# A change to a kernel

A Trainium2 kernel in raw Bass. Each change is traced through the code before it is run; then its result is given, and at the end why.

## The inputs

From the reference program:

~~~python
D_MODEL = 1024
BATCH = 1
SEQ = 1024
DEPTH = 1
CHUNK = 64
D_MIX = D_MODEL
POOL_WIDTH = D_MIX // 2
POOL_WINDOWS = (2, 4, 8, 16)
POOL_GROUPS = len(POOL_WINDOWS)
POOL_CH = POOL_WIDTH // POOL_GROUPS
HEAD_DIM = 64
N_Q_HEADS = (D_MIX - POOL_WIDTH) // HEAD_DIM
N_KV_HEADS = 2
Q_PER_KV = N_Q_HEADS // N_KV_HEADS
WINDOW = 128
N_WIN_CHUNKS = WINDOW // CHUNK
D_FF = 4 * D_MODEL
Q_WIDTH = N_Q_HEADS * HEAD_DIM
KV_WIDTH = N_KV_HEADS * HEAD_DIM
IN_WIDTH = POOL_WIDTH + Q_WIDTH + 2 * KV_WIDTH
NORM_EPS = 1e-6
MASK_VALUE = -1e30
kernel_name = "hybrid_pool_swa_sink_alibi_trunk"
_drawn_inputs = setup_inputs
def setup_inputs(seed: int = 0) -> dict:
    key = jax.random.key(seed)
    ks = jax.random.split(key, 12)
    f32 = jnp.float32
    x = jax.random.normal(ks[0], (BATCH, SEQ, D_MODEL), f32)
    norm1_g = 1.0 + 0.05 * jax.random.normal(ks[1], (DEPTH, D_MODEL), f32)
    w_in = jax.random.normal(ks[2], (DEPTH, D_MODEL, IN_WIDTH), f32) * D_MODEL ** -0.5
    pool_w = jax.random.normal(ks[3], (DEPTH, POOL_GROUPS, POOL_CH, POOL_CH), f32) * POOL_CH ** -0.5
    pool_scale = 1.0 + 0.1 * jax.random.normal(ks[4], (DEPTH, POOL_WIDTH), f32)
    q_norm_g = 1.0 + 0.05 * jax.random.normal(ks[5], (DEPTH, HEAD_DIM), f32)
    k_norm_g = 1.0 + 0.05 * jax.random.normal(ks[6], (DEPTH, HEAD_DIM), f32)
    sinks = 0.5 * jax.random.normal(ks[7], (DEPTH, N_Q_HEADS), f32)
    w_out = jax.random.normal(ks[8], (DEPTH, D_MIX, D_MODEL), f32) * D_MIX ** -0.5
    norm2_g = 1.0 + 0.05 * jax.random.normal(ks[9], (DEPTH, D_MODEL), f32)
    w_up = jax.random.normal(ks[10], (DEPTH, D_MODEL, D_FF), f32) * D_MODEL ** -0.5
    w_down = jax.random.normal(ks[11], (DEPTH, D_FF, D_MODEL), f32) * D_FF ** -0.5
    return {"x": x, "norm1_g": norm1_g, "w_in": w_in, "pool_w": pool_w,
            "pool_scale": pool_scale, "q_norm_g": q_norm_g, "k_norm_g": k_norm_g,
            "sinks": sinks, "w_out": w_out, "norm2_g": norm2_g,
            "w_up": w_up, "w_down": w_down}
def setup_inputs(seed=0):
    import zlib
    import numpy as np
    out = dict(_drawn_inputs(seed))
    spreads = {}
    factors = {'q_norm_g': 7.525, 'k_norm_g': 7.373, 'sinks': 8.0}
    for name, (base, spread) in spreads.items():
        noise = np.random.default_rng([zlib.crc32(name.encode()), seed]).standard_normal(out[name].shape)
        drawn = base * np.exp(spread * noise) if base else spread * noise
        out[name] = __import__('jax').numpy.asarray(drawn.astype(out[name].dtype))
    for name, factor in factors.items():
        out[name] = (out[name] * factor).astype(out[name].dtype)
    return out
~~~

## The kernel

This version passes the check below. Parts that the changes do not touch are left out, as marked.

~~~python
import concourse.bass as bass
from concourse import mybir
from contextlib import ExitStack
F32 = mybir.dt.float32
F32R = mybir.dt.float32r
BF16 = mybir.dt.bfloat16
ALU = mybir.AluOpType
ACT = mybir.ActivationFunctionType
AX = mybir.AxisListType
P = 128
BANK = 512
HI, LO = 0, 1
def hybrid_trunk(nc, x, norm1_g, w_in, pool_w, pool_scale, q_norm_g, k_norm_g, sinks,
                 w_out, norm2_g, w_up, w_down, out):
    SEQ, D = x.shape[1], x.shape[2]
    IN_W = w_in.shape[2]
    GROUPS = pool_w.shape[1]
    POOL_W = pool_scale.shape[1]
    HD = q_norm_g.shape[1]
    NQ = sinks.shape[1]
    D_FF = w_up.shape[2]
    CHUNK = HD
    Q_W = NQ * HD
    KT = D // P
    NT = SEQ // P
    NCH = 2 * NT
    PAIRS = NQ // 2
    WINDOWS = [2 << g for g in range(GROUPS)]
    HALO = WINDOWS[-1]
    EPS = 1e-6
    MASK = -1e30
    FC = 4
    CH_FF = FC * P
    NC_FF = D_FF // CH_FF
# ... lines 35 to 42 left out
    with ExitStack() as ctx:
        def sem(name):
            return ctx.enter_context(nc.semaphore(name))
        act = ctx.enter_context(nc.sbuf_tensor("act", [P, 2, KT, SEQ], F32R))
        act_f = act[:, :, :, :].bitcast(F32)
        WGT = 2 * KT * IN_W
        wgt = ctx.enter_context(nc.sbuf_tensor("wgt", [P, WGT], F32R))
# ... lines 50 to 53 left out
        DNW = 2 * FC * BANK
# ... lines 55 to 57 left out
        UPW = 2 * KT * P
# ... lines 59 to 61 left out
        FREE = 16336
        mem = ctx.enter_context(nc.sbuf_tensor("mem", [P, FREE], F32))
        at = [0]
        def take(words):
            a = at[0]
            at[0] += words
            assert at[0] <= FREE
            return a
        def view(a, words):
            return mem[:, a:a + words]
        KV_W = 2 * P
        UB = HALO + P
# ... lines 74 to 78 left out
        a_xn = take(D)
        a_bp = take(D)
        a_junk = take(D // 2)
        x_slot = [view(a_x + i * D, D) for i in range(2)]
        u_tok = view(a_A, POOL_W)
        qkv = view(a_A + POOL_W, Q_W + KV_W)
# ... lines 85 to 90 left out
        win_b = view(b, 3 * UB).rearrange("p (g s) -> p g s", g=3); b += 3 * UB
        assert b <= a_B + 4 * D
        scores = [view(a_C + i * BANK, BANK).rearrange("p (t j) -> p t j", t=PAIRS) for i in range(2)]
        probs_T = [view(a_C + D + i * BANK, BANK) for i in range(2)]
        values = view(a_C + 2 * D, 8 * P).rearrange("p (r c n) -> p r c n", r=4, c=2)
        x_norm = view(a_xn, D)
        bias = view(a_bp, BANK).rearrange("p (t j) -> p t j", t=PAIRS)
        pool_map = view(a_bp + BANK, BANK).rearrange("p (g n) -> p g n", g=GROUPS)
        junk = view(a_junk, D // 2).bitcast(BF16)
        w_in_stage = ([view(a_C + i * IN_W, IN_W) for i in range(2)] + [view(a_A, IN_W)]
                      + [view(a_B + i * IN_W, IN_W) for i in range(3)])
        w_out_stage = [view(a, D) for a in (a_ws, a_ws + D, a_x, a_x + D, a_xn)]
        W_OUT_SLOT = [0, 1, 2, 3, 4, 0, 1, 4]
# ... lines 104 to 107 left out
        up_stage = [view(a_C + i * D, D).rearrange("p (k n) -> p k n", k=KT) for i in range(2)]
        relu_buf = [view(a_C + 2 * D + i * BANK, BANK) for i in range(2)]
        down_stage = [view(a_ws, 2 * D).rearrange("p (f n) -> p f n", f=FC),
                      view(a_xn, 2 * D).rearrange("p (f n) -> p f n", f=FC)]
        ident = view(take(P), P)
        small = lambda n: view(take(n), n)
        g1 = small(KT)
        q_gain, k_gain = small(1), small(1)
        neg_sink = small(PAIRS)
        pool_sc = small(GROUPS)
        minus_half = small(10)
        edge = small(GROUPS * HALO).rearrange("p (g j) -> p g j", g=GROUPS)
        NH = NQ + 2
        ssq, var, rinv = small(2 * NT), small(2 * NT), small(2 * NT)
        h_ssq, h_var, h_rinv = small(NH), small(NH), small(NH)
        pair = lambda: [small(PAIRS) for _ in range(2)]
        smax, neg_max, sink_gap, sink_exp, row_sum, denom, inv_den = (pair() for _ in range(7))
        bank = [ctx.enter_context(nc.psum_tensor(f"bank{i}", [P, BANK], F32)) for i in range(8)]
        KV_B, Q_B, U_B = 2, 3, 4
        XT_B = [[0, 1], [5, 6]]
        UT_B, QT_B, KT_B = 0, 1, 7
        MIX_B, SC_B, OUT_B = 0, [5, 6], [7, 1]
        TOK_B = [2, 3, 4, 0]
        Z_B = [1, 7]
        gain1_in, consts_in = sem("gain1_in"), sem("consts_in")
        x_in = [sem(f"x_in{i}") for i in range(2)]
        resid_in = [sem(f"resid_in{i}") for i in range(NT)]
        norm2_in = sem("norm2_in")
        w_in_in = [sem(f"w_in_in{i}") for i in range(6)]
        w_out_in = [sem(f"w_out_in{i}") for i in range(5)]
        up_in = [sem(f"up_in{i}") for i in range(2)]
        down_in = [sem(f"down_in{i}") for i in range(2)]
        stored = sem("stored")
        zeroed, setup_pool, setup_dve, setup_done = sem("zeroed"), sem("setup_pool"), sem("setup_dve"), sem("setup_done")
        pads_ready = sem("pads_ready")
        sumsq_ready, var_ready, rinv_ready, x_norm_ready = sem("sumsq_ready"), sem("var_ready"), sem("rinv_ready"), sem("x_norm_ready")
        xT_done, xT_hi, xT_lo = sem("xT_done"), sem("xT_hi"), sem("xT_lo")
        w_in_hi, w_in_lo = sem("w_in_hi"), sem("w_in_lo")
        rows_hi, rows_lo = sem("rows_hi"), sem("rows_lo")
        up_hi, up_lo = sem("up_hi"), sem("up_lo")
        in_done = sem("in_done")
        kv_copied, q_copied, u_copied = sem("kv_copied"), sem("q_copied"), sem("u_copied")
# ... lines 150 to 159 left out
            "exp_done", "denom_ready", "inv_ready", "probs_ready"))
        pT_done, pT_copied, pv_done, att_hi, att_lo = (sem(n) for n in (
            "pT_done", "pT_copied", "pv_done", "att_hi", "att_lo"))
        tok_done, tok_added = sem("tok_done"), sem("tok_added")
        z_done, relu_done, sq_done, hid_hi, hid_lo = (sem(n) for n in (
            "z_done", "relu_done", "sq_done", "hid_hi", "hid_lo"))
        N_CONST = 7 + GROUPS
        HALF = SEQ // 2
        ORDER = [(2 * p + i, h) for p in range(FC // 2) for h in range(2) for i in range(2)]
        NZ = len(ORDER)
        NTOK = 2 * NT
        def tile(t):
            return slice(t * P, (t + 1) * P)
        block = ctx.enter_context(nc.Block())
        @block.sync
        def _(sp):
            def load_x(t):
                if t >= 2:
                    sp.wait_ge(x_norm_ready, t - 1)
                sp.dma_start(x_slot[t % 2], x_t[t]).then_inc(x_in[t % 2], 16)
            def load_w_in(k):
                if k >= 6:
                    sp.wait_ge(w_in_lo, k - 5)
                sp.dma_start(w_in_stage[k % 6], w_in_k[k]).then_inc(w_in_in[k % 6], 16)
            def load_w_out(k):
                slot = W_OUT_SLOT[k]
                if slot in W_OUT_SLOT[:k]:
                    sp.wait_ge(rows_lo, W_OUT_SLOT.index(slot) + 1)
                dst, done = w_out_stage[slot], w_out_in[slot]
                if k < KT // 2:
                    sp.dma_start(dst, w_out_k[k]).then_inc(done, 16)
                else:
                    for s in range(2):
                        r = POOL_W + (s * PAIRS + k - KT // 2) * HD
                        sp.dma_start(dst[s * HD:(s + 1) * HD, :], w_out[0, r:r + HD, :]).then_inc(done, 16)
            def load_up(slot, c, f):
                sp.dma_start(up_stage[slot], w_up_k[:, :, bass.ds(c * CH_FF + f * P, P)]).then_inc(up_in[slot], 16)
            def load_down(c, dh):
                sp.dma_start(down_stage[dh], w_down_c[c, :, :, dh * BANK:(dh + 1) * BANK]).then_inc(down_in[dh], 16)
            load_x(0)
            for k in range(6):
                load_w_in(k)
            load_x(1)
            for k in range(6, KT):
                load_w_in(k)
            with nc.allow_non_contiguous_dma(reason="small per-partition gains"):
                sp.dma_start(pool_sc, pool_scale[0].rearrange("(g p) -> p g", p=P)).then_inc(consts_in, 16)
                for s in range(2):
                    half = slice(s * HD, (s + 1) * HD)
                    sp.dma_start(q_gain[half, :], q_norm_g[0].rearrange("(p a) -> p a", a=1)).then_inc(consts_in, 16)
                    sp.dma_start(k_gain[half, :], k_norm_g[0].rearrange("(p a) -> p a", a=1)).then_inc(consts_in, 16)
                    sp.dma_start(neg_sink[half, :],
                                   sinks[0:1, s * PAIRS:(s + 1) * PAIRS].to_broadcast([HD, PAIRS])).then_inc(consts_in, 16)
                for g in range(GROUPS):
                    sp.dma_start(pool_map[:, g, :], pool_w_g[:, g, :]).then_inc(consts_in, 16)
            for t in range(2, NT):
                load_x(t)
            sp.wait_ge(setup_done, 1)
            load_w_out(0)
            load_w_out(1)
            sp.wait_ge(x_norm_ready, NT - 1)
            load_w_out(2)
            sp.wait_ge(x_norm_ready, NT)
            load_w_out(3)
            sp.wait_ge(xT_done, 2 * NT)
            load_w_out(4)
            for k in range(5, KT):
                load_w_out(k)
            sp.wait_ge(rows_lo, 4)
            for t in range(2):
                sp.dma_start(resid[t], x_t[t]).then_inc(resid_in[t], 16)
# ... lines 231 to 244 left out
            def chunk(c, first=False, last=False):
                U = c * FC
# ... lines 247 to 250 left out
                if first:
                    sp.wait_ge(xT_done, 4 * NT)
                sp.wait_ge(rows_lo, c * 2 + KT - 1)
                load_down(c, 0)
# ... lines 255 to 272 left out
        def _(pool):
            nc.gpsimd.memset(ident, 0.0).then_inc(setup_pool, 1)
            nc.gpsimd.memset(minus_half, -0.5).then_inc(setup_pool, 1)
            pool.wait_ge(setup_pool, 2)
# ... lines 277 to 286 left out
            def inverse_rms(T):
                pool.wait_ge(sumsq_ready, T + 1)
                nc.gpsimd.tensor_scalar(out=var[:, T:T + 1], in0=ssq[:, T:T + 1], scalar1=1.0 / D, scalar2=EPS,
                                        op0=ALU.mult, op1=ALU.add).then_inc(var_ready, 1)
                pool.wait_ge(var_ready, T + 1)
                nc.gpsimd.tensor_tensor(out=rinv[:, T:T + 1], in0=var[:, T:T + 1], in1=minus_half[:, 0:1],
                                        op=ALU.pow).then_inc(rinv_ready, 1)
            def window_sums(t):
                pool.wait_ge(u_T_ready, t + 1)
# ... lines 296 to 308 left out
            def head_squares(t):
                pool.wait_ge(q_copied, t + 1)
                pool.wait_ge(kv_copied, t + 1)
                qk = qkv[:, 0:Q_W + P]
                nc.gpsimd.tensor_tensor(out=squares, in0=qk, in1=qk, op=ALU.mult).then_inc(squares_ready, 1)
            def head_inverse_rms(t):
                pool.wait_ge(h_ssq_ready, t + 1)
                nc.gpsimd.tensor_scalar(out=h_var, in0=h_ssq, scalar1=1.0 / HD, scalar2=EPS,
                                        op0=ALU.mult, op1=ALU.add).then_inc(h_var_ready, 1)
                pool.wait_ge(h_var_ready, t + 1)
                nc.gpsimd.tensor_tensor(out=h_rinv, in0=h_var, in1=minus_half, op=ALU.pow).then_inc(h_rinv_ready, 1)
# ... lines 320 to 330 left out
                    inverse_rms(t)
            for T in range(NT + 2, 2 * NT):
                inverse_rms(T)
        @block.scalar
        def _(sc):
            def sum_squares(T, src):
                nc.scalar.activation(junk, src, ACT.Square, accum_out=ssq[:, T:T + 1]).then_inc(sumsq_ready, 1)
            def sum_squares_x(t):
                sc.wait_ge(x_in[t % 2], 16 * (t // 2 + 1))
                sum_squares(t, x_slot[t % 2])
            def sum_squares_x1(t):
                sc.wait_ge(tok_added, 2 * t + 2)
                sum_squares(NT + t, resid[t])
            def xT_high(T):
                t = T % NT
                for i in range(2):
                    sc.wait_ge(xT_done, 2 * T + i + 1)
                    src = bank[XT_B[T // NT][i]][:, :].rearrange("p (k n) -> p k n", k=4)
                    nc.scalar.activation(act[:, HI, 4 * i:4 * i + 4, tile(t)], src, ACT.Copy).then_inc(xT_hi, 1)
            def split_w_in(k):
                if k == 0:
                    sc.wait_ge(gain1_in, 16)
                sc.wait_ge(w_in_in[k % 6], 16 * (k // 6 + 1))
                nc.scalar.activation(w_in_s[:, k, HI, :], w_in_stage[k % 6], ACT.Copy,
                                     scale=g1[:, k:k + 1]).then_inc(w_in_hi, 1)
            def split_w_out(k):
                sc.wait_ge(in_done, KT * (NT - 1) + (2 * D * (k + 1) - 1) // (2 * IN_W) + 1)
                sc.wait_ge(w_out_in[W_OUT_SLOT[k]], w_out_count(k))
                nc.scalar.activation(w_out_s[:, k, HI, :], w_out_stage[W_OUT_SLOT[k]], ACT.Copy).then_inc(rows_hi, 1)
            def w_out_count(k):
                return sum(16 if j < KT // 2 else 32 for j in range(k + 1) if W_OUT_SLOT[j] == W_OUT_SLOT[k])
            def copy_in(t):
                if t >= 1:
                    sc.wait_ge(values_ready, t)
                    sc.wait_ge(uT_done, t)
                    sc.wait_ge(kT_done, t)
                sc.wait_ge(in_done, KT * (t + 1))
                nc.scalar.activation(qkv[:, Q_W:Q_W + KV_W], bank[KV_B][:, 0:KV_W], ACT.Copy).then_inc(kv_copied, 1)
                nc.scalar.activation(qkv[:, 0:Q_W].rearrange("p (t s d) -> p s t d", s=2, t=PAIRS),
                                     bank[Q_B][:, :].rearrange("p (s t d) -> p s t d", s=2, t=PAIRS),
                                     ACT.Copy).then_inc(q_copied, 1)
            def copy_u(t):
                nc.scalar.activation(u_tok, bank[U_B][:, :], ACT.Copy).then_inc(u_copied, 1)
            def evac_u(t):
                if t == 0:
                    sc.wait_ge(pads_ready, 1)
                sc.wait_ge(uT_done, t + 1)
                if t >= 1:
                    sc.wait_ge(pooled_ready, t)
                    sc.wait_ge(u_T_ready, t)
                    nc.scalar.activation(u_T[:, :, 0:HALO], u_T[:, :, P:P + HALO], ACT.Copy).then_inc(halo_ready, 1)
                    sc.wait_ge(halo_ready, t)
                nc.scalar.activation(u_T[:, :, HALO:UB], bank[UT_B][:, :].rearrange("p (g n) -> p g n", g=GROUPS),
                                     ACT.Copy).then_inc(u_T_ready, 1)
            def evac_qk(t):
                if t == 0:
                    sc.wait_ge(setup_done, 1)
                sc.wait_ge(qT_done, t + 1)
                src = bank[QT_B][:, :].rearrange("p (t c i) -> p c t i", t=PAIRS, c=2)
                for s in range(2):
                    half = slice(s * HD, (s + 1) * HD)
                    nc.scalar.activation(q_diag[half, :, :, half], src[half, :, :, :], ACT.Copy,
                                         scale=q_gain[half, :]).then_inc(q_diag_ready, 1)
                sc.wait_ge(kT_done, t + 1)
                nc.scalar.activation(keys_T[:, CHUNK + t * P:CHUNK + (t + 1) * P], bank[KT_B][:, 0:P], ACT.Copy,
                                     scale=k_gain).then_inc(keys_ready, 1)
            def evac_probs(t, cs=(0, 1)):
                for c in cs:
                    n = 2 * t + c
                    sc.wait_ge(pT_done, n + 1)
                    if t >= 1:
                        sc.wait_ge(pv_done, n - 1)
                    nc.scalar.activation(probs_T[c], bank[SC_B[c]][:, :], ACT.Copy).then_inc(pT_copied, 1)
            def mix_high(t):
                sc.wait_ge(mix_done, t + 1)
                for g in range(GROUPS):
                    nc.scalar.activation(act[:, HI, g, tile(t)], bank[MIX_B][:, g * P:(g + 1) * P], ACT.Copy,
                                         scale=pool_sc[:, g:g + 1]).then_inc(mix_hi, 1)
            def attention_high(t):
                for c in range(2):
                    n = 2 * t + c
                    sc.wait_ge(pv_done, n + 1)
                    src = bank[OUT_B[c]][:, :].rearrange("p (t s i) -> p s t i", t=PAIRS, s=2)
                    tok = slice(n * CHUNK, (n + 1) * CHUNK)
                    for s in range(2):
                        half = slice(s * HD, (s + 1) * HD)
                        nc.scalar.activation(act[half, HI, 4:8, tok], src[half, s, :, :], ACT.Copy).then_inc(att_hi, 1)
            def exponentials(t, cs=(0, 1)):
                for c in cs:
                    n = 2 * t + c
                    sc.wait_ge(negmax_ready, n + 1)
                    for pr in range(PAIRS):
                        nc.scalar.activation(scores[c][:, pr, :], scores[c][:, pr, :], ACT.Exp,
                                             bias=neg_max[c][:, pr:pr + 1],
                                             accum_out=row_sum[c][:, pr:pr + 1]).then_inc(exp_done, 1)
                    sc.wait_ge(gap_ready, n + 1)
                    nc.scalar.activation(sink_exp[c], sink_gap[c], ACT.Exp).then_inc(exp_done, 1)
            def split_up(slot, U):
                sc.wait_ge(up_in[slot], U * 8 + 16 if slot == 0 else U * 8 + 8)
                nc.scalar.activation(up_s[slot][:, HI, :, :], up_stage[slot], ACT.Copy).then_inc(up_hi, 1)
            def split_down(c, dh):
                sc.wait_ge(down_in[dh], c * 16 + 16)
                nc.scalar.activation(down_s[dh][:, HI, :, :], down_stage[dh], ACT.Copy).then_inc(rows_hi, 1)
            with nc.allow_non_contiguous_dma(reason="small per-partition gains"):
                sc.dma_start(g1, norm1_g[0].rearrange("(k p) -> p k", p=P)).then_inc(gain1_in, 16)
            sum_squares_x(0)
            split_w_in(0)
            xT_high(0)
            for k in range(1, KT):
                if k == 6:
                    sum_squares_x(1)
                split_w_in(k)
            for t in range(NT):
                if t + 1 < NT:
                    xT_high(t + 1)
                if t + 2 < NT:
                    sum_squares_x(t + 2)
                if t == NT - 1:
                    split_w_out(0)
                    split_w_out(1)
                if t >= 1:
                    evac_u(t - 1)
# ... lines 453 to 490 left out
            def chunk(c, first=False, last=False):
                for n, (f, h) in enumerate(ORDER):
                    N = c * NZ + n
# ... lines 494 to 502 left out
                    nc.scalar.activation(hid[:, f, HI, h * HALF:(h + 1) * HALF], relu_buf[n % 2],
                                         ACT.Copy).then_inc(hid_hi, 1)
                    if n in (2, 3):
                        split_up(n - 2, c * FC + n)
# ... lines 507 to 516 left out
        def _(dve):
            def xT_low(T):
                t = T % NT
                for i in range(2):
                    dve.wait_ge(xT_hi, 2 * T + i + 1)
                    src = bank[XT_B[T // NT][i]][:, :].rearrange("p (k n) -> p k n", k=4)
                    nc.vector.tensor_tensor(out=act[:, LO, 4 * i:4 * i + 4, tile(t)], in0=src,
                                            in1=act_f[:, HI, 4 * i:4 * i + 4, tile(t)],
                                            op=ALU.subtract).then_inc(xT_lo, 1)
            def normed_x(t):
                dve.wait_ge(rinv_ready, t + 1)
                if t >= 1:
                    dve.wait_ge(xT_done, 2 * t)
                nc.vector.tensor_scalar(out=x_norm, in0=x_slot[t % 2], scalar1=rinv[:, t:t + 1], scalar2=None,
                                        op0=ALU.mult).then_inc(x_norm_ready, 1)
            def normed_x1(t):
                T = NT + t
                dve.wait_ge(rinv_ready, T + 1)
                dve.wait_ge(xT_done, 2 * T)
                dve.wait_ge(tok_added, 2 * t + 2)
                if t == 0:
                    dve.wait_ge(norm2_in, 16)
                nc.vector.scalar_tensor_tensor(out=x_norm, in0=resid[t], scalar=rinv[:, T:T + 1], in1=norm2_row,
                                               op0=ALU.mult, op1=ALU.mult).then_inc(x_norm_ready, 1)
            def split_w_in(k):
                dve.wait_ge(w_in_hi, k + 1)
                nc.vector.scalar_tensor_tensor(out=w_in_s[:, k, LO, :], in0=w_in_stage[k % 6], scalar=g1[:, k:k + 1],
                                               in1=w_in_s[:, k, HI, :].bitcast(F32), op0=ALU.mult,
                                               op1=ALU.subtract).then_inc(w_in_lo, 1)
            def split_w_out(k):
                dve.wait_ge(rows_hi, k + 1)
                nc.vector.tensor_tensor(out=w_out_s[:, k, LO, :], in0=w_out_stage[W_OUT_SLOT[k]],
                                        in1=w_out_s[:, k, HI, :].bitcast(F32), op=ALU.subtract).then_inc(rows_lo, 1)
            def pooled(t):
                dve.wait_ge(win_step, 4 * t + 4)
                sums = [win_a[:, 0, :], win_b[:, 0, :], win_a[:, 2, :], win_b[:, 2, :]]
                if t == 0:
                    for g in range(GROUPS):
                        nc.vector.tensor_tensor(out=sums[g][:, HALO:2 * HALO], in0=sums[g][:, HALO:2 * HALO],
                                                in1=edge[:, g, :], op=ALU.mult).then_inc(pool_step, 1)
                    dve.wait_ge(pool_step, GROUPS)
                for g in range(GROUPS):
                    nc.vector.scalar_tensor_tensor(out=sums[g][:, HALO:UB], in0=sums[g][:, HALO:UB],
                                                   scalar=1.0 / WINDOWS[g], in1=u_T[:, g, HALO:UB],
                                                   op0=ALU.mult, op1=ALU.subtract).then_inc(
                                                       pooled_ready if g == GROUPS - 1 else pool_step, 1)
            def place_values(t):
                dve.wait_ge(kv_copied, t + 1)
                v = qkv[:, Q_W + P:Q_W + KV_W]
                nc.vector.tensor_copy(values[:, t % 4, 1, :], v)
                nc.vector.tensor_copy(values[HD:P, t % 4, 0, :], v[0:HD, :])
                nc.vector.tensor_copy(values[0:HD, (t + 1) % 4, 0, :], v[HD:P, :]).then_inc(values_ready, 1)
            def head_sums(t):
                dve.wait_ge(squares_ready, t + 1)
                nc.vector.reduce_sum(h_ssq, squares.rearrange("p (h d) -> p h d", d=HD), axis=AX.X).then_inc(h_ssq_ready, 1)
            def head_norm(t):
                dve.wait_ge(h_rinv_ready, t + 1)
                qk = qkv[:, 0:Q_W + P].rearrange("p (h d) -> p h d", d=HD)
                scale = h_rinv.rearrange("p (h a) -> p h a", a=1).to_broadcast([P, NH, HD])
                nc.vector.tensor_tensor(out=qk, in0=qk, in1=scale, op=ALU.mult).then_inc(qk_ready, 1)
            def softmax_head(t, cs=(0, 1)):
                for c in cs:
# ... lines 579 to 587 left out
                    nc.vector.scalar_tensor_tensor(out=neg_max[c], in0=smax[c], scalar=-1.0, in1=neg_sink,
                                                   op0=ALU.mult, op1=ALU.min).then_inc(negmax_ready, 1)
                    dve.wait_ge(negmax_ready, n + 1)
                    nc.vector.tensor_tensor(out=sink_gap[c], in0=neg_max[c], in1=neg_sink,
# ... lines 592 to 605 left out
            def mix_low(t):
                dve.wait_ge(mix_hi, GROUPS * (t + 1))
                for g in range(GROUPS):
                    nc.vector.scalar_tensor_tensor(out=act[:, LO, g, tile(t)], in0=bank[MIX_B][:, g * P:(g + 1) * P],
                                                   scalar=pool_sc[:, g:g + 1], in1=act_f[:, HI, g, tile(t)],
                                                   op0=ALU.mult, op1=ALU.subtract).then_inc(mix_lo, 1)
            def attention_low(t):
                for c in range(2):
                    n = 2 * t + c
                    src = bank[OUT_B[c]][:, :].rearrange("p (t s i) -> p s t i", t=PAIRS, s=2)
                    tok = slice(n * CHUNK, (n + 1) * CHUNK)
                    for s in range(2):
                        dve.wait_ge(att_hi, 2 * n + s + 1)
                        half = slice(s * HD, (s + 1) * HD)
                        nc.vector.tensor_tensor(out=act[half, LO, 4:8, tok], in0=src[half, s, :, :],
                                                in1=act_f[half, HI, 4:8, tok], op=ALU.subtract).then_inc(att_lo, 1)
            def add_out(G, t, dh):
                dve.wait_ge(tok_done, G + 1)
                dst = resid[t][:, dh * BANK:(dh + 1) * BANK]
                nc.vector.tensor_tensor(out=dst, in0=bank[TOK_B[(2 * t + dh) % 4 if isinstance(G, int) and G < NTOK
                                                              else (dh * NT + t) % 4]][:, :],
                                        in1=dst, op=ALU.add).then_inc(tok_added, 1)
            def add_x1(t):
                dve.wait_ge(resid_in[t], 16)
                add_out(2 * t, t, 0)
                add_out(2 * t + 1, t, 1)
            def split_up(slot, U):
                dve.wait_ge(up_hi, U + 1)
                nc.vector.tensor_tensor(out=up_s[slot][:, LO, :, :], in0=up_stage[slot],
                                        in1=up_s[slot][:, HI, :, :].bitcast(F32), op=ALU.subtract).then_inc(up_lo, 1)
            def split_down(c, dh):
                dve.wait_ge(rows_hi, c * 2 + KT + dh + 1)
                nc.vector.tensor_tensor(out=down_s[dh][:, LO, :, :], in0=down_stage[dh],
                                        in1=down_s[dh][:, HI, :, :].bitcast(F32), op=ALU.subtract).then_inc(rows_lo, 1)
            dve.wait_ge(setup_pool, 6)
            steps = [0]
            def step(ins):
                steps[0] += 1
                ins.then_inc(setup_dve, 1)
                dve.wait_ge(setup_dve, steps[0])
# ... lines 646 to 652 left out
            def window_edges():
                for g, w in enumerate(WINDOWS):
                    step(nc.vector.tensor_scalar(out=edge[:, g, :], in0=edge[:, g, :], scalar1=float(w), scalar2=None,
                                                 op0=ALU.min))
                step(nc.vector.reciprocal(edge, edge))
                for g, w in enumerate(WINDOWS):
                    step(nc.vector.tensor_scalar(out=edge[:, g, :], in0=edge[:, g, :], scalar1=float(w), scalar2=None,
                                                 op0=ALU.mult))
            normed_x(0)
            split_w_in(0)
            xT_low(0)
            for k in range(1, KT):
                if k == 6:
                    normed_x(1)
                split_w_in(k)
            xT_low(1)
            dve.wait_ge(w_in_lo, KT)
            nc.vector.memset(keys_T[:, 0:CHUNK], 0.0).then_inc(zeroed, 1)
            nc.vector.memset(q_diag, 0.0).then_inc(zeroed, 1)
            nc.vector.memset(u_T[:, :, 0:HALO], 0.0).then_inc(zeroed, 1)
# ... lines 673 to 675 left out
            dve.wait_ge(pads_ready, 1)
            dve.wait_ge(consts_in, 16 * N_CONST)
            step(nc.vector.tensor_scalar(out=q_gain, in0=q_gain, scalar1=HD ** -0.5, scalar2=None, op0=ALU.mult))
            nc.vector.tensor_scalar(out=neg_sink, in0=neg_sink, scalar1=-1.0, scalar2=None,
                                    op0=ALU.mult).then_inc(setup_done, 1)
            dve.wait_ge(setup_done, 1)
            for t in range(NT):
                if 1 <= t < NT - 1:
                    xT_low(t + 1)
                if t + 2 < NT:
                    normed_x(t + 2)
                if t == NT - 1:
                    for k in range(4):
                        split_w_out(k)
                if t >= 1:
                    pooled(t - 1)
                if t == NT - 1:
# ... lines 693 to 733 left out
            def chunk(c, first=False, last=False):
# ... lines 735 to 748 left out
                for dh in range(2):
                    for t in range(NT):
                        G = (c + 1) * NTOK + dh * NT + t
# ... lines 752 to 758 left out
        def _(pe):
            def passes(out_ap, lhs, rhs, first, last):
                nc.tensor.matmul(out_ap, lhs[HI], rhs[HI], start=first, stop=False)
                nc.tensor.matmul(out_ap, lhs[HI], rhs[LO], start=False, stop=False)
                return nc.tensor.matmul(out_ap, lhs[LO], rhs[HI], start=False, stop=last)
            def transpose_x(T):
                stage = T // NT
                pe.wait_ge(x_norm_ready, T + 1)
                if T == 0:
                    pe.wait_ge(setup_pool, 6)
                if stage == 0 and T >= 3:
                    pe.wait_ge(mix_lo, GROUPS * (T - 2))
                    if T >= 4:
                        pe.wait_ge(att_lo, 4 * (T - 3))
                if stage == 0 and T == 1:
                    pe.wait_ge(xT_lo, 2)
                if stage == 1 and T > NT:
                    pe.wait_ge(xT_lo, 2 * T)
                for i in range(2):
                    for k in range(4):
                        last = nc.tensor.transpose(bank[XT_B[stage][i]][:, k * P:(k + 1) * P],
                                                   x_norm[:, (4 * i + k) * P:(4 * i + k + 1) * P], ident)
                    last.then_inc(xT_done, 1)
            def project_in(t, ks):
                lhs = lambda k: [act[:, part, k, tile(t)] for part in (HI, LO)]
                rhs = lambda k, a, n: [w_in_s[:, k, part, a:a + n] for part in (HI, LO)]
                for k in ks:
                    if k in (0, KT // 2):
                        pe.wait_ge(xT_lo, 2 * t + (1 if k == 0 else 2))
                    if t == 0:
                        pe.wait_ge(w_in_lo, k + 1)
                    first, stop = k == 0, k == KT - 1
                    if k == 0 and t >= 1:
                        pe.wait_ge(kv_copied, t)
                    passes(bank[KV_B][:, 0:KV_W], lhs(k), rhs(k, POOL_W + Q_W, KV_W), first, stop)
                    if k == 0 and t >= 1:
                        pe.wait_ge(q_copied, t)
                    passes(bank[Q_B][:, :], lhs(k), rhs(k, POOL_W, Q_W), first, stop)
                    if k == 0 and t >= 1:
                        pe.wait_ge(u_copied, t)
                    last = passes(bank[U_B][:, :], lhs(k), rhs(k, 0, POOL_W), first, stop)
                    last.then_inc(in_done, 1)
            def project_out(t, ks):
                for k in ks:
                    if k == 0:
# ... lines 804 to 806 left out
                        if t == 0:
                            pe.wait_ge(kv_copied, NT)
                            pe.wait_ge(q_copied, NT)
                        if t == 1:
                            pe.wait_ge(u_copied, NT)
                            pe.wait_ge(mix_lo, GROUPS * NT)
                        if t == NT - 1:
                            pe.wait_ge(mix_lo, GROUPS * NT)
                    if k == KT // 2:
                        pe.wait_ge(att_lo, 4 * (t + 1))
# ... lines 817 to 825 left out
            def transpose_in(t):
                pe.wait_ge(u_copied, t + 1)
                if t + 2 < NT:
                    pe.wait_ge(xT_lo, 2 * (t + 3))
                else:
                    pe.wait_ge(mix_lo, GROUPS * t)
                    pe.wait_ge(att_lo, 4 * (t - 1))
                for g in range(GROUPS):
# ... lines 834 to 839 left out
                if t >= 2:
                    pe.wait_ge(att_lo, 4 * (t - 1))
                nc.tensor.transpose(bank[KT_B][:, 0:P], qkv[:, Q_W:Q_W + P], ident).then_inc(kT_done, 1)
            def transpose_probs(t):
                for c in range(2):
                    pe.wait_ge(probs_ready, PAIRS * (2 * t + c + 1))
                    for pr in range(PAIRS):
                        last = nc.tensor.transpose(bank[SC_B[c]][:, pr * P:(pr + 1) * P], scores[c][:, pr, :], ident)
                    last.then_inc(pT_done, 1)
            def mix(t):
                pe.wait_ge(pooled_ready, t + 1)
                pe.wait_ge(u_T_ready, t + 1)
                windows = [win_a[:, 0, :], win_b[:, 0, :], win_a[:, 2, :], win_b[:, 2, :]]
                for g in range(GROUPS):
                    last = nc.tensor.matmul(bank[MIX_B][:, g * P:(g + 1) * P], pool_map[:, g, :],
                                            windows[g][:, HALO:UB], start=True, stop=True)
                last.then_inc(mix_done, 1)
            def score(t):
                pe.wait_ge(q_diag_ready, 2 * (t + 1))
                pe.wait_ge(keys_ready, t + 1)
                for c in range(2):
                    n = 2 * t + c
                    if t >= 1:
                        pe.wait_ge(pT_copied, n - 1)
                    for pr in range(PAIRS):
                        last = nc.tensor.matmul(bank[SC_B[c]][:, pr * P:(pr + 1) * P], q_diag[:, c, pr, :],
                                                keys_T[:, n * CHUNK:(n + 2) * CHUNK], start=True, stop=True)
                    last.then_inc(scores_done, 1)
            def attend(t):
                pe.wait_ge(values_ready, t + 1)
                if t + 1 < NT:
                    pe.wait_ge(q_diag_ready, 2 * (t + 2))
                    pe.wait_ge(keys_ready, t + 2)
                for c in range(2):
                    n = 2 * t + c
                    pe.wait_ge(pT_copied, n + 1)
                    nc.tensor.matmul(bank[OUT_B[c]][:, :], values[:, t % 4, c, :], probs_T[c],
                                     start=True, stop=True).then_inc(pv_done, 1)
            transpose_x(0)
            for t in range(NT):
                a, b = (6, 6) if t == 0 else (2, 4 if t in (1, NT - 1) else 5)
                project_in(t, range(0, a))
                if t + 1 < NT:
                    transpose_x(t + 1)
                project_in(t, range(a, b))
                if t >= 1:
                    transpose_in(t - 1)
# ... lines 887 to 912 left out
            def hidden(c, n, first):
# ... lines 914 to 919 left out
                if first and n < 4:
                    pe.wait_ge(xT_lo, 2 * (NT + NT // 2 * (h + 1)))
                if not (first and n < 2):
                    pe.wait_ge(relu_done, c * NZ + n - 1)
# ... lines 924 to 928 left out
            def down(c):
                for dh in range(2):
                    pe.wait_ge(rows_lo, c * 2 + KT + dh + 1)
                    for t in range(NT):
                        g = dh * NT + t
                        pe.wait_ge(tok_added, (c + 1) * NTOK + g - 3)
                        if t % (NT // 2) == 0 and dh == 0:
                            pe.wait_ge(hid_lo, c * NZ + (NZ - 2 if t == 0 else NZ))
                        for f in range(FC):
                            last = passes(bank[TOK_B[g % 4]][:, :], [hid[:, f, part, tile(t)] for part in (HI, LO)],
                                          [down_s[dh][:, part, f, :] for part in (HI, LO)], f == 0, f == FC - 1)
                        last.then_inc(tok_done, 1)
# ... lines 941 to 949 left out
_INS = ["x", "norm1_g", "w_in", "pool_w", "pool_scale", "q_norm_g", "k_norm_g", "sinks",
        "w_out", "norm2_g", "w_up", "w_down"]
def kernel(**inputs):
# ... lines 953 to 957 left out
    for name in _INS:
        a = np.ascontiguousarray(inputs[name])
        arrays[f"in_{name}"] = a
        args.append(nc.dram_tensor(f"in_{name}", a.shape, mybir.dt.from_np(a.dtype), kind="ExternalInput").ap())
    shape = arrays["in_x"].shape
    args.append(nc.dram_tensor("out_x", shape, F32, kind="ExternalOutput").ap())
# ... lines 964 to 967 left out
~~~

## The check

Each version is built for the chip and then run in the instruction-level simulator with its race detector on. The run must end, and the outputs must be finite and agree with the reference within bounds. A version can fail by a data race, a semaphore race, a deadlock, NaN or inf, wrong values, a read of memory that it has not written, or a refusal by the build. The simulator fills memory that was never written with NaN and refuses most reads of bytes that still belong to an earlier tile.

## Change 1, to the kernel above

~~~diff
--- before.py
+++ after.py
@@ -94,6 +94,7 @@
         probs_T = [view(a_C + D + i * BANK, BANK) for i in range(2)]
         values = view(a_C + 2 * D, 8 * P).rearrange("p (r c n) -> p r c n", r=4, c=2)
         x_norm = view(a_xn, D)
+        gain_rows = view(a_xn, P)[0:KT + GROUPS, :]
         bias = view(a_bp, BANK).rearrange("p (t j) -> p t j", t=PAIRS)
         pool_map = view(a_bp + BANK, BANK).rearrange("p (g n) -> p g n", g=GROUPS)
         junk = view(a_junk, D // 2).bitcast(BF16)
@@ -111,10 +112,10 @@
                       view(a_xn, 2 * D).rearrange("p (f n) -> p f n", f=FC)]
         ident = view(take(P), P)
         small = lambda n: view(take(n), n)
-        g1 = small(KT)
+        gains = small(KT + GROUPS)
+        g1, pool_sc = gains[:, 0:KT], gains[:, KT:KT + GROUPS]
         q_gain, k_gain = small(1), small(1)
         neg_sink = small(PAIRS)
-        pool_sc = small(GROUPS)
         minus_half = small(10)
         edge = small(GROUPS * HALO).rearrange("p (g j) -> p g j", g=GROUPS)
         NH = NQ + 2
@@ -126,10 +127,11 @@
         KV_B, Q_B, U_B = 2, 3, 4
         XT_B = [[0, 1], [5, 6]]
         UT_B, QT_B, KT_B = 0, 1, 7
+        GAIN_B = 7
         MIX_B, SC_B, OUT_B = 0, [5, 6], [7, 1]
         TOK_B = [2, 3, 4, 0]
         Z_B = [1, 7]
-        gain1_in, consts_in = sem("gain1_in"), sem("consts_in")
+        gain_rows_in, consts_in = sem("gain_rows_in"), sem("consts_in")
         x_in = [sem(f"x_in{i}") for i in range(2)]
         resid_in = [sem(f"resid_in{i}") for i in range(NT)]
         norm2_in = sem("norm2_in")
@@ -140,6 +142,7 @@
         stored = sem("stored")
         zeroed, setup_pool, setup_dve, setup_done = sem("zeroed"), sem("setup_pool"), sem("setup_dve"), sem("setup_done")
         pads_ready = sem("pads_ready")
+        gains_done, gains_ready = sem("gains_done"), sem("gains_ready")
         sumsq_ready, var_ready, rinv_ready, x_norm_ready = sem("sumsq_ready"), sem("var_ready"), sem("rinv_ready"), sem("x_norm_ready")
         xT_done, xT_hi, xT_lo = sem("xT_done"), sem("xT_hi"), sem("xT_lo")
         w_in_hi, w_in_lo = sem("w_in_hi"), sem("w_in_lo")
@@ -163,7 +166,7 @@
         tok_done, tok_added = sem("tok_done"), sem("tok_added")
         z_done, relu_done, sq_done, hid_hi, hid_lo = (sem(n) for n in (
             "z_done", "relu_done", "sq_done", "hid_hi", "hid_lo"))
-        N_CONST = 7 + GROUPS
+        N_CONST = 6 + GROUPS
         HALF = SEQ // 2
         ORDER = [(2 * p + i, h) for p in range(FC // 2) for h in range(2) for i in range(2)]
         NZ = len(ORDER)
@@ -175,7 +178,8 @@
         def _(sp):
             def load_x(t):
                 if t >= 2:
-                    sp.wait_ge(x_norm_ready, t - 1)
+                    sp.wait_ge(xT_done, 2 * (t - 1))
+                    sp.wait_ge(sumsq_ready, t - 1)
                 sp.dma_start(x_slot[t % 2], x_t[t]).then_inc(x_in[t % 2], 16)
             def load_w_in(k):
                 if k >= 6:
@@ -197,13 +201,10 @@
             def load_down(c, dh):
                 sp.dma_start(down_stage[dh], w_down_c[c, :, :, dh * BANK:(dh + 1) * BANK]).then_inc(down_in[dh], 16)
             load_x(0)
-            for k in range(6):
+            for k in range(KT):
                 load_w_in(k)
             load_x(1)
-            for k in range(6, KT):
-                load_w_in(k)
             with nc.allow_non_contiguous_dma(reason="small per-partition gains"):
-                sp.dma_start(pool_sc, pool_scale[0].rearrange("(g p) -> p g", p=P)).then_inc(consts_in, 16)
                 for s in range(2):
                     half = slice(s * HD, (s + 1) * HD)
                     sp.dma_start(q_gain[half, :], q_norm_g[0].rearrange("(p a) -> p a", a=1)).then_inc(consts_in, 16)
@@ -217,11 +218,13 @@
             sp.wait_ge(setup_done, 1)
             load_w_out(0)
             load_w_out(1)
-            sp.wait_ge(x_norm_ready, NT - 1)
+            sp.wait_ge(xT_done, 2 * (NT - 1))
+            sp.wait_ge(sumsq_ready, NT - 1)
             load_w_out(2)
-            sp.wait_ge(x_norm_ready, NT)
+            sp.wait_ge(xT_done, 2 * NT)
+            sp.wait_ge(sumsq_ready, NT)
             load_w_out(3)
-            sp.wait_ge(xT_done, 2 * NT)
+            sp.wait_ge(gains_done, 1)
             load_w_out(4)
             for k in range(5, KT):
                 load_w_out(k)
@@ -334,6 +337,8 @@
         @block.scalar
         def _(sc):
             def sum_squares(T, src):
+                if T >= 1:
+                    sc.wait_ge(sumsq_ready, T)
                 nc.scalar.activation(junk, src, ACT.Square, accum_out=ssq[:, T:T + 1]).then_inc(sumsq_ready, 1)
             def sum_squares_x(t):
                 sc.wait_ge(x_in[t % 2], 16 * (t // 2 + 1))
@@ -349,7 +354,7 @@
                     nc.scalar.activation(act[:, HI, 4 * i:4 * i + 4, tile(t)], src, ACT.Copy).then_inc(xT_hi, 1)
             def split_w_in(k):
                 if k == 0:
-                    sc.wait_ge(gain1_in, 16)
+                    sc.wait_ge(gains_ready, 1)
                 sc.wait_ge(w_in_in[k % 6], 16 * (k // 6 + 1))
                 nc.scalar.activation(w_in_s[:, k, HI, :], w_in_stage[k % 6], ACT.Copy,
                                      scale=g1[:, k:k + 1]).then_inc(w_in_hi, 1)
@@ -365,12 +370,14 @@
                     sc.wait_ge(uT_done, t)
                     sc.wait_ge(kT_done, t)
                 sc.wait_ge(in_done, KT * (t + 1))
-                nc.scalar.activation(qkv[:, Q_W:Q_W + KV_W], bank[KV_B][:, 0:KV_W], ACT.Copy).then_inc(kv_copied, 1)
+                sc.wait_ge(rinv_ready, t + 1)
+                nc.scalar.activation(qkv[:, Q_W:Q_W + KV_W], bank[KV_B][:, 0:KV_W], ACT.Copy,
+                                     scale=rinv[:, t:t + 1]).then_inc(kv_copied, 1)
                 nc.scalar.activation(qkv[:, 0:Q_W].rearrange("p (t s d) -> p s t d", s=2, t=PAIRS),
                                      bank[Q_B][:, :].rearrange("p (s t d) -> p s t d", s=2, t=PAIRS),
-                                     ACT.Copy).then_inc(q_copied, 1)
+                                     ACT.Copy, scale=rinv[:, t:t + 1]).then_inc(q_copied, 1)
             def copy_u(t):
-                nc.scalar.activation(u_tok, bank[U_B][:, :], ACT.Copy).then_inc(u_copied, 1)
+                nc.scalar.activation(u_tok, bank[U_B][:, :], ACT.Copy, scale=rinv[:, t:t + 1]).then_inc(u_copied, 1)
             def evac_u(t):
                 if t == 0:
                     sc.wait_ge(pads_ready, 1)
@@ -431,18 +438,21 @@
             def split_down(c, dh):
                 sc.wait_ge(down_in[dh], c * 16 + 16)
                 nc.scalar.activation(down_s[dh][:, HI, :, :], down_stage[dh], ACT.Copy).then_inc(rows_hi, 1)
-            with nc.allow_non_contiguous_dma(reason="small per-partition gains"):
-                sc.dma_start(g1, norm1_g[0].rearrange("(k p) -> p k", p=P)).then_inc(gain1_in, 16)
-            sum_squares_x(0)
-            split_w_in(0)
+            sc.dma_start(gain_rows[0:KT, :], norm1_g[0].rearrange("(k p) -> k p", p=P)).then_inc(gain_rows_in, 16)
+            sc.dma_start(gain_rows[KT:KT + GROUPS, :],
+                         pool_scale[0].rearrange("(g p) -> g p", p=P)).then_inc(gain_rows_in, 16)
+            sc.wait_ge(gains_done, 1)
+            nc.scalar.activation(gains, bank[GAIN_B][:, 0:KT + GROUPS], ACT.Copy).then_inc(gains_ready, 1)
             xT_high(0)
-            for k in range(1, KT):
-                if k == 6:
-                    sum_squares_x(1)
+            for k in range(KT):
+                if k == 4:
+                    sum_squares_x(0)
                 split_w_in(k)
             for t in range(NT):
                 if t + 1 < NT:
                     xT_high(t + 1)
+                if t == 0:
+                    sum_squares_x(1)
                 if t + 2 < NT:
                     sum_squares_x(t + 2)
                 if t == NT - 1:
@@ -523,12 +533,6 @@
                     nc.vector.tensor_tensor(out=act[:, LO, 4 * i:4 * i + 4, tile(t)], in0=src,
                                             in1=act_f[:, HI, 4 * i:4 * i + 4, tile(t)],
                                             op=ALU.subtract).then_inc(xT_lo, 1)
-            def normed_x(t):
-                dve.wait_ge(rinv_ready, t + 1)
-                if t >= 1:
-                    dve.wait_ge(xT_done, 2 * t)
-                nc.vector.tensor_scalar(out=x_norm, in0=x_slot[t % 2], scalar1=rinv[:, t:t + 1], scalar2=None,
-                                        op0=ALU.mult).then_inc(x_norm_ready, 1)
             def normed_x1(t):
                 T = NT + t
                 dve.wait_ge(rinv_ready, T + 1)
@@ -539,6 +543,8 @@
                 nc.vector.scalar_tensor_tensor(out=x_norm, in0=resid[t], scalar=rinv[:, T:T + 1], in1=norm2_row,
                                                op0=ALU.mult, op1=ALU.mult).then_inc(x_norm_ready, 1)
             def split_w_in(k):
+                if k == 0:
+                    dve.wait_ge(gains_ready, 1)
                 dve.wait_ge(w_in_hi, k + 1)
                 nc.vector.scalar_tensor_tensor(out=w_in_s[:, k, LO, :], in0=w_in_stage[k % 6], scalar=g1[:, k:k + 1],
                                                in1=w_in_s[:, k, HI, :].bitcast(F32), op0=ALU.mult,
@@ -658,12 +664,8 @@
                 for g, w in enumerate(WINDOWS):
                     step(nc.vector.tensor_scalar(out=edge[:, g, :], in0=edge[:, g, :], scalar1=float(w), scalar2=None,
                                                  op0=ALU.mult))
-            normed_x(0)
-            split_w_in(0)
             xT_low(0)
-            for k in range(1, KT):
-                if k == 6:
-                    normed_x(1)
+            for k in range(KT):
                 split_w_in(k)
             xT_low(1)
             dve.wait_ge(w_in_lo, KT)
@@ -682,8 +684,6 @@
             for t in range(NT):
                 if 1 <= t < NT - 1:
                     xT_low(t + 1)
-                if t + 2 < NT:
-                    normed_x(t + 2)
                 if t == NT - 1:
                     for k in range(4):
                         split_w_out(k)
@@ -763,9 +763,11 @@
                 return nc.tensor.matmul(out_ap, lhs[LO], rhs[HI], start=False, stop=last)
             def transpose_x(T):
                 stage = T // NT
-                pe.wait_ge(x_norm_ready, T + 1)
-                if T == 0:
-                    pe.wait_ge(setup_pool, 6)
+                src = x_slot[T % 2] if stage == 0 else x_norm
+                if stage == 0:
+                    pe.wait_ge(x_in[T % 2], 16 * (T // 2 + 1))
+                else:
+                    pe.wait_ge(x_norm_ready, T - NT + 1)
                 if stage == 0 and T >= 3:
                     pe.wait_ge(mix_lo, GROUPS * (T - 2))
                     if T >= 4:
@@ -777,7 +779,7 @@
                 for i in range(2):
                     for k in range(4):
                         last = nc.tensor.transpose(bank[XT_B[stage][i]][:, k * P:(k + 1) * P],
-                                                   x_norm[:, (4 * i + k) * P:(4 * i + k + 1) * P], ident)
+                                                   src[:, (4 * i + k) * P:(4 * i + k + 1) * P], ident)
                     last.then_inc(xT_done, 1)
             def project_in(t, ks):
                 lhs = lambda k: [act[:, part, k, tile(t)] for part in (HI, LO)]
@@ -875,9 +877,13 @@
                     pe.wait_ge(pT_copied, n + 1)
                     nc.tensor.matmul(bank[OUT_B[c]][:, :], values[:, t % 4, c, :], probs_T[c],
                                      start=True, stop=True).then_inc(pv_done, 1)
+            pe.wait_ge(gain_rows_in, 32)
+            pe.wait_ge(setup_pool, 6)
+            nc.tensor.transpose(bank[GAIN_B][:, 0:KT + GROUPS], gain_rows,
+                                ident[0:KT + GROUPS, 0:KT + GROUPS]).then_inc(gains_done, 1)
             transpose_x(0)
             for t in range(NT):
-                a, b = (6, 6) if t == 0 else (2, 4 if t in (1, NT - 1) else 5)
+                a, b = (7, 7) if t == 0 else (2, 4 if t in (1, NT - 1) else 5)
                 project_in(t, range(0, a))
                 if t + 1 < NT:
                     transpose_x(t + 1)
~~~

### Trace

1. The diff, hunk by hunk, without judgement:
- `gain_rows`: 12 partitions by 128 words over `x_norm` at `a_xn`.
- `gains = small(12)` is sliced into `g1` and `pool_sc`.
- `GAIN_B = 7`; semaphore `gain_rows_in` replaces `gain1_in`; `gains_done` and `gains_ready` are new; `N_CONST` is 6 + GROUPS.
- SP: `load_x` and the `w_out` slots 2, 3 and 4 wait on `xT_done`, `sumsq_ready` and `gains_done`; the loads are reordered.
- ScalarE: self-wait in `sum_squares`; gains copy; PSUM copies scaled by `rinv`; squares moved.
- VectorE: `normed_x` and its calls are removed; a `gains_ready` wait is added.
- PE: gain transpose; `transpose_x` reads `x_slot` in stage 0; its `x_norm_ready` wait becomes `x_in`; `(6, 6)` becomes `(7, 7)`.

2. Gain path. Two DMAs fill rows 0..7 and 8..11, and each adds 16. PE waits `gain_rows_in` 32 and `setup_pool` 6, the latter covering `ident`. The transpose takes a [12,128] input with a 12x12 identity and writes [128,12] fp32 into bank 7, which is legal for PE. ScalarE waits `gains_done` 1, copies, and increments `gains_ready`. ScalarE's `split_w_in(0)` and VectorE's both wait `gains_ready` 1. `pool_sc` is read by `mix_high` on ScalarE after that wait, and by `mix_low` after `mix_hi`. Every new name is written before its first read.

3. Are the `gain_rows` bytes overwritten too early? `x_norm` is first written by `normed_x1(0)`, far later. `load_w_out(4)` targets `a_xn` and follows `sp.wait_ge(gains_done, 1)`, so the read is finished. Bank 7 is next written by `transpose_in(0)`, behind `pe.wait_ge(u_copied, 1)`, an increment that ScalarE makes after it awaited `gains_ready`. Closed.

4. Constant count: 2 × 3 DMAs in the half loop plus 4 `pool_map` DMAs make 10, and `N_CONST` = 6 + 4 = 10. It matches.

5. Does startup cycle? PE needs the two gain DMAs and `setup_pool` 6. The pool setup precedes the printed definition of `inverse_rms`; some of its lines (277 to 286) are left out. ScalarE then runs `xT_high(0)` against `xT_done` 1, from `transpose_x(0)` after `x_in[0]` 16. `load_w_in(6)` needs `w_in_lo` 1 and `load_w_in(7)` needs 2; slots 0 and 1 are split before either load is consumed. `load_x(1)` follows. PE's first `project_in` takes k = 0..6 and needs `w_in_lo` 7, and none of that needs tile 1. `sum_squares_x(0)` at k = 4 precedes `copy_in(0)`, whose `rinv_ready` 1 comes from it. No cycle appears in the printed lines.

6. `x_slot` reuse. `load_x(2)` waits `xT_done` 2 and `sumsq_ready` 1, so both readers of tile 0 are finished. `load_x(5)` waits `xT_done` 8 and `sumsq_ready` 4, covering tile 3 in slot 1. `load_x(7)` waits 12 and 6, covering tile 5. `load_w_out(2)` onto slot 0 waits 14 and 7 (tile 6); `load_w_out(3)` onto slot 1 waits 16 and 8 (tile 7). All covered. The `x_in[0]` 16 waits of PE and ScalarE are both past before the second increment is issued.

7. Arithmetic. The projection is linear per token, so scaling rows of `bank[KV_B]`, `bank[Q_B]` and `bank[U_B]` by `rinv[:, t]` equals normalising x first. The wait in `copy_in` covers the kv and q copies, and also `copy_u(t)` if it follows on ScalarE; that call site lies in lines left out.

8. Stage 1 of `transpose_x`. `normed_x1(t)` is now the only printed incrementer of `x_norm_ready`, and PE waits `T - NT + 1`: 1 for T = 8, 8 for T = 15. Consistent.

9. The removed block carried waits. In stage 0, PE's old `x_norm_ready` T + 1 also meant that VectorE had reached `normed_x(T)`. For T = 2 that call sat in loop trip t = 0, after `xT_low(1)`. What now protects banks 0 and 1, from which `xT_low(T-1)` reads?
- T = 1: `if stage == 0 and T == 1: pe.wait_ge(xT_lo, 2)` covers both banks of tile 0.
- T = 3 (PE trip t = 2): `mix_lo` 4 comes from VectorE's `mix_low(0)`. Its input chain goes through `transpose_in(0)`, which waits `xT_lo` 2·(0+3) = 6, so both halves of tile 2 are read. Closed.
- T = 7: `mix_lo` 20 and `att_lo` 16 belong to tiles up to 4 and 3. `transpose_in(4)`, needed for mix tile 4, waits `xT_lo` 14, so tile 6 is covered.
- T = 2: neither the T == 1 branch nor the T >= 3 branch applies. Only `x_in[0]` 32 remains.

10. T = 2 by hand. PE trip t = 1 has a = 2, so it runs `project_in(1, range(0, 2))`. At k = 0 it waits `xT_lo` 2·1 + 1 = 3. The wait for 4 stands at k == KT // 2 = 4, outside this range. At k = 0 it also waits `kv_copied`, `q_copied` and `u_copied` 1. Then `transpose_x(2)` writes bank 0 and bank 1. `xT_lo` 3 is the increment of `xT_low(1)` with i = 0, which reads bank 0. The i = 1 half reads bank 1 and gives `xT_lo` 4, for which PE has not waited.

11. Is there an indirect edge? `w_in_lo` 8 is incremented before VectorE's `xT_low(1)` starts, so it says nothing. `kv_copied` 1 comes from ScalarE, whose printed waits up to there are `xT_done`, `x_in`, `in_done`, `sumsq_ready` and `rinv_ready` 1. Pool's `rinv_ready` 1 cannot depend on VectorE after `xT_low(1)`, since in the old order `normed_x(0)` needed it first. `x_in[0]` 32 comes from `load_x(2)`, which waits only `xT_done` 2 and `sumsq_ready` 1. The `xT_lo` 6 wait of `transpose_in(0)` comes after `transpose_x(2)`. Parts of the ScalarE and PE loops (453 to 490, 887 to 912) are left out; the printed lines supply no edge.

12. Consequence: a PE write of bank 1, all partitions, is unordered with a VectorE read of the same bytes. The Trainium skill's PSUM page says that engines must be guarded per bank and quadrant by semaphore, and that a TensorE write against a VectorE read there is a collision. With usual timing the read may finish first, since PE has many matmuls in between, so values may be right while the ordering is still missing.

13. Forecast: the gain path, slot reuse, counts and arithmetic hold. The fault met first should be the unordered pair of `transpose_x(2)` into bank 1 and `xT_low(1)`, i = 1, exposed by dropping the `x_norm_ready` wait. No printed line forces a deadlock or wrong values before it. A data race report is expected, with an unseen wait in the left-out lines as the main doubt.

Verdict before the run: it fails with a data race (chance of passing: 10 in 100).

### Result

The version failed with a data race.

~~~text
PsumBankConflict: PSUM bank conflict (core 0): PE WRITE(bank1) and the earlier DVE READ(bank1) both use PSUM bank 1, partitions 0-31, and nothing orders them: the earlier instruction is DVE instruction #21 and engine PE is only synchronized with DVE instructions through #20.
Prior Instruction I-1313 : DVE TensorTensor wait:S[xT_hi]>=4 out=[dt.float32r@act_set+12416:[[16384, 128], [1024, 4], [1, 128]]] in=[dt.float32@bank1_set:[[512, 128], [1, 512]], dt.float32@act_set+4224:[[16384, 128], [1024, 4], [1, 128]]] op=AluOpType.subtract  update:S[xT_lo]++1
Current Instruction I-2445 :  PE Matmult out=[dt.float32@bank1_set:[[512, 128], [1, 128]]] in=[dt.float32@mem_set+15872:[[16336, 128], [1, 128]], dt.float32@mem_set+512:[[16336, 128], [1, 128]]] start_tensor_calc=True stop_tensor_calc=True is_transpose=True tile_size=(128, 128) tile_position=(0, 0) 
~~~

## Trying a fix

Steps 9 to 11 found this fault. The PE write of bank 1 is `transpose_x(2)`; DVE instruction #21 is `xT_low(1)` with i = 1, which waits `xT_hi` 4 and makes `xT_lo` 4. PE has reached only #20, `xT_lo` 3. The repair must supply `xT_lo` 4 before T = 2.

~~~diff
--- before.py
+++ after.py
@@ -773,6 +773,6 @@
                     if T >= 4:
                         pe.wait_ge(att_lo, 4 * (T - 3))
-                if stage == 0 and T == 1:
-                    pe.wait_ge(xT_lo, 2)
+                if stage == 0 and T in (1, 2):
+                    pe.wait_ge(xT_lo, 2 * T)
                 if stage == 1 and T > NT:
                     pe.wait_ge(xT_lo, 2 * T)
~~~

The wait for `xT_lo` 4 puts both bank reads of `xT_low(1)` before `transpose_x(2)`. It needs only `transpose_x(1)`, `xT_high(1)` and the eight weight splits, none of which waits for tile 2, so no cycle arises. Later tiles are covered by `transpose_in`, which waits `xT_lo` 6 and up before the next transpose. The remaining risk is a second lost edge, or a stale `x_norm_ready` count, in left-out lines. Chance of passing: 84 in 100.

The patched version passed the check.

The run confirms that `xT_lo` 4 closes the edge; the patched version was not run on a chip. The patch cures the fault. It gives up the overlap of `transpose_x(2)` with the second half of `xT_low(1)`, and no part of the change. The forecast's "It needs only" is too short: `xT_low(1)` also follows the `setup_pool` 6 wait, the gain path and `xT_low(0)`, none of which needs tile 2.

## Why change 1 failed

The deciding rule is in the Trainium skill's PSUM page: two engines on one bank and quadrant must be ordered by a semaphore. In the passing kernel `pe.wait_ge(x_norm_ready, T + 1)` did this, since `normed_x(2)` stood after `xT_low(1)` on VectorE. A chip lacks the order too: an overlap would be a bank collision, and a late read would see tile 2's data.

The trace in hindsight. The forecast was right. Step 10 decided it, and step 9 had found the edge lost with `normed_x`. Step 11's lists of waits are too short, though its conclusion holds. ScalarE's printed waits before `kv_copied` 1 also include `gains_done`, `gains_ready` and `w_in_in`, and before `load_x(2)` SP's queue has also waited `w_in_lo` 1 and 2 in `load_w_in(6)` and `load_w_in(7)`; all of these are met without `xT_low(1)`. Step 7 rested on the unseen call of `copy_u`, step 5 on unseen Pool setup, and step 11 on unseen parts of the ScalarE and PE loops. The message settles step 11's doubt, since PE was synchronized only through the preceding VectorE instruction. The pass of the patched version, which differs from the failing one only in this wait, also settles, for the simulator, the gain path, `x_slot` reuse and startup order of steps 2 to 8.

To carry over. When a change removes an instruction whose semaphore another engine awaited, list the earlier instructions on the removed instruction's queue that the wait also covered, and check each PSUM bank reuse by index, halves of a tile included.
